# A change to a kernel

A Trainium2 kernel in Tile for eight cores. Each change is traced through the code before it is run; then its result is given, and at the end why.

## The inputs

From the reference program:

~~~python
D_MODEL = 1024
BATCH = 1
SEQ = 2048
DEPTH = 1
DELTA_HEAD_DIM = 128
DELTA_WIDTH = D_MODEL // 2
N_DELTA_HEADS = DELTA_WIDTH // DELTA_HEAD_DIM
SHORT_CONV = 5
CHUNK = 64
POOL_WINDOWS = (2, 4, 8, 16)
N_POOL_GROUPS = len(POOL_WINDOWS)
POOL_WIDTH = D_MODEL - DELTA_WIDTH
POOL_GROUP_DIM = POOL_WIDTH // N_POOL_GROUPS
MIX_WIDTH = DELTA_WIDTH + POOL_WIDTH
IN_COLS = 4 * DELTA_WIDTH + 4 * N_DELTA_HEADS + POOL_WIDTH
N_EXPERTS = 16
EC_CAPACITY = 2
EXPERT_FF = 2 * D_MODEL
RMS_EPS = 1e-6
kernel_name = 'hybrid_deltanet_pool_ecmoe_encoder'
_drawn_inputs = setup_float32
def setup_float32(seed: int = 0) -> dict:
    key = jax.random.key(0)
    ks = jax.random.split(key, 20)
    H = N_DELTA_HEADS
    nrm = lambda k, shape, fan_in: jax.random.normal(k, shape, jnp.float32) * (fan_in ** -0.5)
    gain = lambda k, shape: 1.0 + 0.02 * jax.random.normal(k, shape, jnp.float32)
    def dt_bias(k):
        dt = jnp.exp(jax.random.uniform(k, (DEPTH, H), jnp.float32, math.log(1e-3), math.log(1e-1)))
        return dt + jnp.log(-jnp.expm1(-dt))
    return {
        'x': jax.random.normal(ks[0], (BATCH, SEQ, D_MODEL), jnp.float32),
        'norm_mix_w': gain(ks[1], (DEPTH, D_MODEL)),
        'w_in': nrm(ks[2], (DEPTH, D_MODEL, IN_COLS), D_MODEL),
        'conv_w': nrm(ks[3], (DEPTH, SHORT_CONV, 3 * DELTA_WIDTH), SHORT_CONV),
        'a_log_fwd': jnp.log(jax.random.uniform(ks[4], (DEPTH, H), jnp.float32, 1.0, 16.0)),
        'dt_bias_fwd': dt_bias(ks[5]),
        'a_log_bwd': jnp.log(jax.random.uniform(ks[6], (DEPTH, H), jnp.float32, 1.0, 16.0)),
        'dt_bias_bwd': dt_bias(ks[7]),
        'head_norm_w': gain(ks[8], (DEPTH, DELTA_HEAD_DIM)),
        'pool_w': nrm(ks[9], (DEPTH, N_POOL_GROUPS, POOL_GROUP_DIM, POOL_GROUP_DIM), POOL_GROUP_DIM),
        'pool_scale': gain(ks[10], (DEPTH, POOL_WIDTH)),
        'w_out': nrm(ks[11], (DEPTH, MIX_WIDTH, D_MODEL), MIX_WIDTH),
        'norm_ffn_w': gain(ks[12], (DEPTH, D_MODEL)),
        'router_w': nrm(ks[13], (DEPTH, D_MODEL, N_EXPERTS), D_MODEL),
        'expert_w_gate': nrm(ks[14], (DEPTH, N_EXPERTS, D_MODEL, EXPERT_FF), D_MODEL),
        'expert_w_up': nrm(ks[15], (DEPTH, N_EXPERTS, D_MODEL, EXPERT_FF), D_MODEL),
        'expert_w_down': nrm(ks[16], (DEPTH, N_EXPERTS, EXPERT_FF, D_MODEL), EXPERT_FF),
        'norm_final_w': gain(ks[17], (D_MODEL,)),
    }
def setup_float32(seed=0):
    import zlib
    import numpy as np
    out = dict(_drawn_inputs(seed))
    spreads = {}
    factors = {'norm_mix_w': 3.033,
     'a_log_fwd': 3.184,
     'head_norm_w': 5.873,
     'pool_scale': 4.106,
     'norm_ffn_w': 4.433,
     'norm_final_w': 2.876}
    for name, (base, spread) in spreads.items():
        noise = np.random.default_rng([zlib.crc32(name.encode()), seed]).standard_normal(out[name].shape)
        drawn = base * np.exp(spread * noise) if base else spread * noise
        out[name] = __import__('jax').numpy.asarray(drawn.astype(out[name].dtype))
    for name, factor in factors.items():
        out[name] = (out[name] * factor).astype(out[name].dtype)
    return out
def setup_inputs():
    return {k: jnp.asarray(v).astype(jnp.bfloat16) for k, v in setup_float32(0).items()}
~~~

## The kernel

This version passes the check below. Parts that the changes do not touch are left out, as marked.

~~~python
import numpy as np
from concourse import mybir, bass
BF = mybir.dt.bfloat16
F32 = mybir.dt.float32
H16 = mybir.dt.float16
U32 = mybir.dt.uint32
ALU = mybir.AluOpType
ACT = mybir.ActivationFunctionType
AX = mybir.AxisListType
C8 = ("core_a", "core_b", "hbm")
GROUPS = [list(range(8))]
EPS = 1e-6
OFFSET = 7
NSET = 3
NWA, NWB = 2, 7
def input_shard_spec():
    w = (None, C8, None, None)
    return {"expert_w_gate": w, "expert_w_up": w, "expert_w_down": w}
def _consts():
    i = np.arange(128)
    row, col = i[:, None], i[None, :]
    lev = np.zeros((128, 7, 128), np.float32)
    for n, s in enumerate([1, 2, 4, 8, 16, 32, 64]):
        lev[:, n, :] = ((row // (2 * s)) == (col // (2 * s))) & ((row // s) % 2 == 1) & ((col // s) % 2 == 0)
    halo = np.ones((8, 16, 1), np.float32)
    halo[0, :8] = 0
    halo[7, 8:] = 0
    pw = np.zeros((3, 272, 4, 256), np.float32)
    for v, blk in enumerate((0, 1, 7)):
        for g, w in enumerate((2, 4, 8, 16)):
            lo, hi = w // 2, w - w // 2 - 1
            for j in range(256):
                t = 256 * blk + j
                a, b = max(t - lo, 0), min(t + hi + 1, 2048)
                pw[v, a - 256 * blk + 8:b - 256 * blk + 8, g, j] = 1.0 / (b - a)
                pw[v, j + 8, g, j] -= 1.0
    pw = pw.reshape(3, 272, 1024)
    pos = np.zeros((128, 16, 2), np.float32)
    for c in range(16):
        pos[:, c, 0] = 2 * i + c % 2
        pos[:, c, 1] = c // 2
    rev = np.eye(128)[::-1]
    ij = np.concatenate([np.eye(128), rev], 1)
    misc = np.zeros((128, 256 + 128 + 32 + 896), np.float32)
    misc[:, 0:256] = np.arange(256)[None]
    misc[:, 256:384] = (row < col)
    misc[:, 384:416] = pos.reshape(128, 32)
    misc[:, 416:1312] = lev.reshape(128, 896)
    f = np.zeros((128, 4, 128), np.float32)
    f[:, 0] = rev
    f[:, 1] = row <= col
    f[:, 2] = np.where(col >= row, 1e30, 0.0)
    sgn = np.tile(np.repeat([1.0, -1.0, 1.0, -1.0], 4)[None], (128, 1))
    f[:, 3, 0:16] = sgn
    return dict(ij=ij.astype(np.float16), cf=f.reshape(128, 512).astype(np.float32), halo=halo, pw=pw.astype(np.float16), misc=misc.astype(np.float16))
def kernel(tc, ins, outs):
    nc = tc.nc
    V, S, G, PE = nc.vector, nc.scalar, nc.gpsimd, nc.tensor
    cst = _consts()
    ij_d = nc.inline_tensor(cst["ij"], name="identrev")
    cf_d = nc.inline_tensor(cst["cf"], name="cfmask")
    halo_d = nc.inline_tensor(cst["halo"], name="haloflag")
    pw_d = nc.inline_tensor(cst["pw"], name="poolwin")
    misc_d = nc.inline_tensor(cst["misc"], name="miscc")
    hall_d = nc.dram_tensor("hall", [2048, 1024], H16)
    acc_d = [nc.dram_tensor(f"acc{e}", [2048, 1024], BF) for e in range(2)]
    pid = nc.partition_id()
    dirv = pid // 4
    with tc.sbuf_pool(name="sb", bufs=1) as sb, tc.psum_pool(name="ps", bufs=1) as ps:
        pool_st = tc.sbuf_pool(name="pst", bufs=1, side="right", reuse_waits="tile")
        sst = pool_st.__enter__()
        pool_u = tc.sbuf_pool(name="pu", bufs=1, reuse_waits="tile")
        su = pool_u.__enter__()
        pool_ab = tc.sbuf_pool(name="pab", bufs=1, reuse_waits="tile")
        sab = pool_ab.__enter__()
        pool_a1 = tc.sbuf_pool(name="pa1", bufs=1, reuse_waits="tile")
        sa1 = pool_a1.__enter__()
        Bz, Zz = [], []
        for lst, nm in ((Bz, "Bz"), (Zz, "Zz")):
            for j in range(NSET):
                lst.append(sst.tile([128, 6, 4, 128], H16, name=f"{nm}{j}"))
        S.preload_act_table_set("natural_log_exp_and_others")
        mh = sb.tile([128, 8], F32, name="mh")
        V.memset(mh[:], -0.5)
        epst = sb.tile([128, 1], F32, name="epst")
        V.memset(epst[:], EPS)
        def rsq(ap):
            G.tensor_tensor(out=ap, in0=ap, in1=mh[0:ap.shape[0], 0:ap.shape[1]], op=ALU.pow)
        def rsq_act(ap, n):
            S.activation(out=ap, in_=ap, func=ACT.Ln, scale=1.0 / n, bias=epst[0:ap.shape[0], :])
            S.activation(out=ap, in_=ap, func=ACT.Exp, scale=-0.5)
        def big(shape=(128, 512), dt=F32):
            return ps.tile(list(shape), dt, name="big", tag="big", bufs=5)
        x = ins["x"][0]
        xt = sb.tile([128, 2, 1024], BF, name="xt")
        xv = x[bass.ds(pid * 256, 256), :].rearrange("(i p) d -> p i d", p=128)
        xh = sa1.tile([16, 1024], BF, name="xh")
        ij = sb.tile([128, 256], H16, name="ij")
        ident, rev = ij[:, 0:128], ij[:, 128:256]
        vec = sb.tile([68, 128], BF, name="vec")
        hflag = sb.tile([16, 1], F32, name="hflag")
        nc.sync.dma_start(out=xt[:, 0, :], in_=xv[:, 0, :])
        nc.scalar.dma_start(out=ij[:], in_=ij_d[:, :])
        nc.sync.dma_start(out=xh[0:8, :], in_=x[bass.ds((pid * 256 + 2040) % 2048, 8), :])
        nc.sync.dma_start(out=xh[8:16, :], in_=x[bass.ds((pid * 256 + 256) % 2048, 8), :])
        nc.scalar.dma_start(out=vec[60:68, :], in_=ins["norm_mix_w"].rearrange("o (c p) -> (o c) p", p=128))
        nc.sync.dma_start(out=xt[:, 1, :], in_=xv[:, 1, :])
        nc.scalar.dma_start(out=vec[0:60, :], in_=ins["conv_w"][0].rearrange("s (c p) -> (s c) p", p=128))
        nc.scalar.dma_start(out=hflag[:], in_=halo_d[bass.ds(pid, 1), :, :].rearrange("o p f -> (o p) f"))
        alog = sa1.tile([128, 8], BF, name="alog")
        dtb = sa1.tile([128, 2, 2, 4], BF, name="dtb")
# ... lines 112 to 115 left out
        win = [(su if j >= 4 else sa1 if j < 3 else sab).tile([128, 8, n], BF, name=f"win{j}") for j, n in enumerate((512, 16, 512, 512, 512, 512))]
        wi = ins["w_in"][0].rearrange("(k p) c -> p k c", p=128)
        cols = (512, 2048, 0, 1024, 1536, 2064)
        for j, a in enumerate(cols):
            nc.sync.dma_start(out=win[j][:], in_=wi[:, :, a:a + win[j].shape[2]])
        wk, wab, wq, wv, wz, wu = win
        cf = sb.tile([128, 4, 128], F32, name="cf")
        G.dma_start(out=cf[:].rearrange("p a b -> p (a b)"), in_=cf_d[:, :])
        revf, trif = cf[:, 0, :], cf[:, 1, :]
        for j in range(NSET):
            for t in (Bz[j], Zz[j]):
                G.memset(t[:].rearrange("p l c s -> p (l c s)"), 0.0)
        misc = sb.tile([128, 1312], H16, name="misc")
        G.dma_start(out=misc[:], in_=misc_d[:, :])
        iota, tris, pos = misc[:, 0:256], misc[:, 256:384], misc[:, 384:416]
        lev = misc[:, 416:1312].rearrange("p (l s) -> p l s", l=7)
        vec2 = sb.tile([13, 128], BF, name="vec2")
        G.dma_start(out=vec2[0:8, :], in_=ins["norm_ffn_w"].rearrange("o (c p) -> (o c) p", p=128))
        G.dma_start(out=vec2[8:9, :], in_=ins["head_norm_w"][:, :])
        G.dma_start(out=vec2[9:13, :], in_=ins["pool_scale"].rearrange("o (c p) -> (o c) p", p=128))
        rwt = sb.tile([128, 8, 16], BF, name="rwt")
        poolw = sb.tile([128, 4, 128], BF, name="poolw")
        pwin = su.tile([128, 3, 1024], H16, name="pwin")
        nc.sync.dma_start(out=poolw[:], in_=ins["pool_w"][0].rearrange("g c d -> c g d"))
        edge = (pid + 6) // 7 + pid // 7
        nc.sync.dma_start(out=pwin[:, 0:2, :], in_=pw_d[bass.ds(edge, 1), 0:256, :].rearrange("o (a p) f -> p (o a) f", p=128))
        nc.sync.dma_start(out=pwin[0:16, 2, :], in_=pw_d[bass.ds(edge, 1), 256:272, :].rearrange("o p f -> p (o f)"))
        nc.sync.dma_start(out=rwt[:], in_=ins["router_w"][0].rearrange("(k p) e -> p k e", p=128))
        ones_b = sb.tile([128, 128], H16, name="ones_b")
        V.memset(ones_b[:], 1.0)
        ones_f = sb.tile([128, 128], F32, name="ones_f")
        V.memset(ones_f[:], 1.0)
        ident_b = sb.tile([128, 128], BF, name="ident_b")
        def keep_warm(n):
            warm = big((128, 128))
            for j in range(n):
                PE.matmul(warm[:], lhsT=ones_b[:], rhs=ones_b[:], start=True, stop=True)
        E_ = mybir.EngineType
        man0 = tc.manual_schedule(engines={E_.PE, E_.Activation, E_.DVE})
        man0.__enter__()
        keep_warm(32)
        vecT = sb.tile([128, 68], F32, name="vecT")
        wmix = vecT[:, 60:68]
        diag = sab.tile([128, 60, 128], H16, name="diag")
        def diags(wch):
            for h in range(4):
                for s in range(5):
                    j = 12 * s + 4 * wch + h
                    V.tensor_scalar(out=diag[:, j, :], in0=ident, scalar1=vecT[:, j:j + 1], scalar2=None, op0=ALU.mult)
        junk = sb.tile([128, 1024], BF, name="junk")
        junk2 = sa1.tile([128, 1024], BF, name="junk2")
        ss = sa1.tile([128, 4], F32, name="ss")
        V.memset(ss[:], 1.0)
        xn = sa1.tile([128, 2, 1024], H16, name="xn")
        xnh = sa1.tile([16, 1024], H16, name="xnh")
        xT = su.tile([128, 8, 272], H16, name="xT")
        S.activation(out=junk[:], in_=xt[:, 0, :], func=ACT.Square, accum_out=ss[:, 0:1])
        rsq_act(ss[:, 0:1], 1024)
        V.scalar_tensor_tensor(out=junk2[:], in0=xt[:, 1, :], scalar=1.0, in1=xt[:, 1, :], op0=ALU.mult, op1=ALU.mult, accum_out=ss[:, 1:2])
# ... lines 175 to 179 left out
        S.activation(out=junk[0:16, :], in_=xh[:], func=ACT.Square, accum_out=ss[0:16, 2:3])
        rsq_act(ss[0:16, 2:3], 1024)
        xps = [big((128, 8, 128), H16) for i in range(3)]
        def norm_x(i):
            V.tensor_scalar(out=xn[:, i, :], in0=xt[:, i, :], scalar1=ss[:, i:i + 1], scalar2=None, op0=ALU.mult)
            for k in range(8):
                PE.transpose(xps[i][:, k, :], xn[:, i, 128 * k:128 * k + 128], ident)
        def scale_x(i):
            V.tensor_tensor(out=xT[:, :, 8 + 128 * i:136 + 128 * i], in0=xps[i][:], in1=wmix.unsqueeze(2).broadcast_to([128, 8, 128]), op=ALU.mult)
        norm_x(0)
        norm_x(1)
        V.tensor_tensor(out=ss[0:16, 2:3], in0=ss[0:16, 2:3], in1=hflag[:], op=ALU.mult)
# ... lines 192 to 198 left out
        V.tensor_tensor(out=xT[:, :, 0:8], in0=p[:, :, 0:8], in1=wmix.unsqueeze(2).broadcast_to([128, 8, 8]), op=ALU.mult)
        V.tensor_tensor(out=xT[:, :, 264:272], in0=p[:, :, 8:16], in1=wmix.unsqueeze(2).broadcast_to([128, 8, 8]), op=ALU.mult)
        keep_warm(6)
        Mg = sab.tile([128, 8, 2, 2], F32, name="Mg")
        nea = sa1.tile([128, 8], F32, name="nea")
        sp = sa1.tile([128, 3, 2, 16], F32, name="sp")
        gb = sa1.tile([128, 2, 2, 2, 4], F32, name="gb")
# ... lines 206 to 223 left out
        def gate_beta_rev():
            p = big((128, 2, 2, 4))
            PE.matmul(p[:], lhsT=revf, rhs=gb[:, :, 1], start=True, stop=True)
            for i in range(2):
                V.tensor_copy(Mg[:, 4:8, 1 - i].rearrange("p h w -> p w h"), p[:, i])
        Mk = sab.tile([128, 8, 2, 256], H16, name="Mk")
        Mq = sab.tile([128, 8, 2, 256], H16, name="Mq")
        pr = sab.tile([128, 12, 260], H16, name="pr")
        ssq = sab.tile([128, 2, 2, 4], F32, name="ssq")
        def proj(wch, w, hs):
            for h in hs:
                ct = 4 * wch + h
                p = big((128, 260))
                for k in range(8):
                    PE.matmul(p[:], lhsT=w[:, k, 128 * h:128 * h + 128], rhs=xT[:, k, 6:266], start=(k == 0), stop=(k == 7))
                if h % 2:
                    S.copy(pr[:, ct, :], p[:])
                else:
                    V.tensor_copy(pr[:, ct, :], p[:])
        def conv(wch, i, out):
            p = big()
            for h in range(4):
                ct = 4 * wch + h
                for s in range(5):
                    PE.matmul(p[:, 128 * h:128 * h + 128], lhsT=pr[:, ct, 128 * i + s:128 * i + s + 128], rhs=diag[:, 12 * s + ct, :], start=(s == 0), stop=(s == 4))
            S.activation(out=out, in_=p[:].rearrange("p (h d) -> p h d", h=4), func=ACT.Silu)
        def reverse(Mx, i, eng):
            p = big((128, 4, 128))
            PE.matmul(p[:], lhsT=rev, rhs=Mx[:, 0:4, i, 128:256], start=True, stop=True)
            if eng is S:
                S.copy(Mx[:, 4:8, 1 - i, 128:256], p[:])
            else:
                V.tensor_copy(Mx[:, 4:8, 1 - i, 128:256], p[:])
        sls = {}
        def conv_norm(wch):
            q = 1 if wch == 0 else 0
            for i in range(2):
                t = sab.tile([128, 4, 128], H16, name="sl", bufs=4)
                conv(wch, i, t[:])
                sls[wch, i] = t
                for h in range(4):
                    V.scalar_tensor_tensor(out=junk[:, 128 * h:128 * h + 128], in0=t[:, h, :], scalar=1.0, in1=t[:, h, :], op0=ALU.mult, op1=ALU.mult, accum_out=ssq[:, q, i, h:h + 1])
            sv = ssq[:, q].rearrange("p i h -> p (i h)")
            V.tensor_scalar(out=sv, in0=sv, scalar1=EPS, scalar2=None, op0=ALU.add)
            rsq(sv)
        def scale_t(wch, Mx):
            q = 1 if wch == 0 else 0
            for i in range(2):
                if q:
                    qn = sab.tile([128, 4, 128], H16, name="qn", bufs=2)
# ... lines 274 to 287 left out
        zs = sb.tile([128, 2, 512], H16, name="zs")
        def zproj(i):
            p = big()
            for k in range(8):
                PE.matmul(p[:], lhsT=xT[:, k, 8 + 128 * i:136 + 128 * i], rhs=wz[:, k, :], start=(k == 0), stop=(k == 7))
            zt_ = su.tile([128, 512], F32, name="zt_", bufs=1)
            S.activation(out=zt_[:], in_=p[:], func=ACT.Tanh, scale=0.5)
            V.scalar_tensor_tensor(out=zs[:, i, :], in0=zt_[:], scalar=1.0, in1=p[:], op0=ALU.add, op1=ALU.mult)
# ... lines 296 to 309 left out
        stk = sst.tile([128, 8, 512], H16, name="stk")
        stq = sst.tile([128, 8, 512], H16, name="stq")
        stg = sst.tile([128, 8, 4], F32, name="stg")
        def send(pairs):
            with tc.collective(replica_groups=GROUPS, shared_outs=[d[:] for d, _ in pairs], sems=len(pairs)) as cc:
                for (dst, src), sem in zip(pairs, cc.sems):
                    n = cc.remote_dma_broadcast_einops(dst[:], src[:].rearrange("p s i w -> p s (i w)"), remote_sem=sem, rearrange="R p S f -> S p R f")
                for (dst, src), sem in zip(pairs, cc.sems):
                    cc.wait_inc(sem, n, acquire=[dst[:]])
        send([(stg, Mg), (stk, Mk)])
        conv_norm(0)
# ... lines 321 to 327 left out
        G16 = sb.tile([128, 16, 2], F32, name="G16")
# ... lines 329 to 331 left out
        maskb = sb.tile([128, 128], BF, name="maskb")
# ... lines 333 to 336 left out
        gg = sb.tile([128, 3, 16], F32, name="gg")
        V.tensor_copy(gg[:, 0, :], pg[:, 0, :])
        V.tensor_copy(gg[:, 2, :], pg[:, 1, :])
        V.tensor_tensor(out=gg[:, 1, :], in0=gg[:, 2, :], in1=gg[:, 0, :], op=ALU.subtract)
        eg = sb.tile([128, 3, 16], F32, name="eg")
        S.activation(out=eg[:], in_=gg[:], func=ACT.Exp)
        eg16 = sb.tile([128, 16], H16, name="eg16")
        V.tensor_copy(eg16[:], eg[:, 0, :])
        bw = sb.tile([128, 2, 16], F32, name="bw")
        V.tensor_scalar(out=bw[:, 1, :], in0=G16[:, :, 1], scalar1=-1.0, scalar2=None, op0=ALU.mult)
        V.tensor_tensor(out=bw[:, 0, :], in0=bw[:, 1, :], in1=eg[:, 0, :], op=ALU.mult)
# ... lines 348 to 350 left out
        def rows(gi):
            prow = big((128, 4, 128))
            for c in range(4):
                n = 4 * gi + c
                PE.matmul(prow[:, c, :], lhsT=G16[:, n, 0:1].broadcast_to([128, 128]), rhs=trif, start=True, stop=False)
                PE.matmul(prow[:, c, :], lhsT=ident_b[:], rhs=maskb[:], start=False, stop=True)
            E = sb.tile([128, 4, 128], H16, name="E", bufs=3)
            for c in range(4):
                n = 4 * gi + c
                S.activation(out=E[:, c, :], in_=prow[:, c, :], func=ACT.Exp, scale=-1.0, bias=gg[:, 0, n:n + 1])
            return E
# ... lines 362 to 364 left out
        vecT2 = sb.tile([128, 13], F32, name="vecT2")
        V.tensor_copy(vecT2[:], v2ps[:, 0:13])
        wffn = vecT2[:, 0:8]
        whead = sb.tile([128, 1], F32, name="whead")
        V.tensor_scalar(out=whead[:], in0=vecT2[:, 8:9], scalar1=0.5, scalar2=None, op0=ALU.mult)
        wpool = vecT2[:, 9:13]
        ocT = sb.tile([128, 8, 256], H16, name="ocT")
        ut = su.tile([128, 3, 512], H16, name="ut")
        pd = su.tile([128, 4, 256], H16, name="pd")
        def filler():
# ... lines 375 to 385 left out
            for g in range(4):
                p = big((128, 256))
                for j in range(3):
                    m = 128 if j < 2 else 16
                    PE.matmul(p[:], lhsT=ut[0:m, j, 128 * g:128 * g + 128], rhs=pwin[0:m, j, 256 * g:256 * g + 256], start=(j == 0), stop=(j == 2))
                S.copy(pd[:, g, :], p[:])
                if g % 2:
                    yield
            for g in range(4):
# ... lines 395 to 397 left out
                if g % 2:
                    yield
        pool_a1.__exit__(None, None, None)
        pool_ab.__exit__(None, None, None)
        pool_w = tc.sbuf_pool(name="pw", bufs=1, reuse_waits="tile")
        sw = pool_w.__enter__()
        wout = sw.tile([128, 8, 1024], BF, name="wout")
        pool_c = tc.sbuf_pool(name="pc", bufs=1, side="right", reuse_waits="tile")
        sc = pool_c.__enter__()
        Qg = []
        for gi in range(4):
            t = sc.tile([128, 4, 256], H16, name=f"Qg{gi}")
            for b in range(2):
                nc.sync.dma_start(out=t[:, 2 * b:2 * b + 2, :].rearrange("p i w -> p (i w)"), in_=stq[:].rearrange("p r f -> p (r f)")[:, bass.ds(slot_of[2 * gi + b] * 512, 512)])
            Qg.append(t)
        nc.sync.dma_start(out=wout[:], in_=ins["w_out"][0].rearrange("(k p) c -> p k c", p=128))
        zt = sw.tile([128, 1024], BF, name="zt")
        G.memset(zt[:], 0.0)
        for e in range(2):
            nc.sync.dma_start(out=acc_d[e][:, :].rearrange("(a p) d -> p a d", p=128), in_=zt[:].unsqueeze(1).broadcast_to([128, 16, 1024]))
        wsrc = []
        for e in range(2):
            for f4 in range(4):
                for nm in ("gate", "up"):
                    wsrc.append(ins["expert_w_" + nm][0, e].rearrange("(k p) f -> p k f", p=128)[:, :, 512 * f4:512 * f4 + 512])
            for f4 in range(4):
                wsrc.append(ins["expert_w_down"][0, e].rearrange("(k p) f -> p k f", p=128)[:, 4 * f4:4 * f4 + 4, :])
        wtile = []
        def load_w():
            j = len(wtile)
            if j < 24:
                if j % (NWA + NWB) < NWA:
                    t = sw.tile([128, 4096], BF, name="wt", tag="wt", bufs=NWA)
                else:
                    t = sw2.tile([128, 4096], BF, name="wt2", tag="wt2", bufs=NWB)
                nc.sync.dma_start(out=t[:].rearrange("p (k f) -> p k f", k=8 if j % 12 < 8 else 4), in_=wsrc[j])
                wtile.append(t)
        for j in range(NWA):
            load_w()
        o_all = sb.tile([128, 8, 256], H16, name="o_all")
        def half(ap, l, odd):
            return ap.rearrange("p c (b two s) -> p c b two s", two=2, s=2 ** l)[:, :, :, odd, :]
        res = {}
        def group(gi):
# ... lines 442 to 444 left out
            E = Es[gi]
            Bs, Zs = Bz[gi % NSET], Zz[gi % NSET]
            n0 = 4 * gi
            K, Q = sc.tile([128, 4, 256], H16, name="K", bufs=NSET), Qg[gi]
            for b in range(2):
                V.tensor_copy(K[:, 2 * b:2 * b + 2, :].rearrange("p i w -> p (i w)"), stk[:].rearrange("p r f -> p (r f)")[:, bass.ds(slot_of[2 * gi + b] * 512, 512)])
            kt = lambda c: K[:, c, 0:128]
            kk_ = lambda c: K[:, c, 128:256]
# ... lines 453 to 456 left out
            L = sc.tile([128, 4, 128], H16, name="L", bufs=2)
# ... lines 458 to 460 left out
            T = sc.tile([128, 4, 128], H16, name="T", bufs=NSET)
# ... lines 462 to 469 left out
            TT = sc.tile([128, 4, 128], H16, name="TT", bufs=NSET)
            S.copy(TT[:], pt[:])
            yield
            for l in range(1, 7):
                B, Z = Bs[:, l - 1], Zs[:, l - 1]
# ... lines 475 to 481 left out
                if l < 6:
# ... lines 483 to 491 left out
                    if l == 1:
                        kd = sc.tile([128, 4, 128], H16, name="kd", bufs=NSET)
                        for c in range(4):
                            G.tensor_scalar(out=kd[:, c, :], in0=kk_(c), scalar1=eg[:, 1, n0 + c:n0 + c + 1], scalar2=None, op0=ALU.mult)
                    if l == 2:
                        kw = sc.tile([128, 4, 128], H16, name="kw", bufs=2)
                        for c in range(4):
                            V.tensor_scalar(out=kw[:, c, :], in0=kk_(c), scalar1=bw[:, 0, n0 + c:n0 + c + 1], scalar2=None, op0=ALU.mult)
                    if l == 3:
# ... lines 501 to 504 left out
                        et = sc.tile([128, 4, 128], H16, name="et", bufs=2)
                        S.copy(et[:], pet[:])
                    if l == 4:
# ... lines 508 to 510 left out
                        ER = sc.tile([128, 4, 128], H16, name="ER", bufs=2)
                        S.copy(ER[:], per[:])
                        vb = sc.tile([128, 4, 128], H16, name="vb", bufs=NSET)
                        for c in range(4):
                            V.tensor_scalar(out=vb[:, c, :], in0=Q[:, c, 128:256], scalar1=G16[:, n0 + c, 1:2], scalar2=None, op0=ALU.mult)
                    if l == 5:
# ... lines 517 to 519 left out
                        A = sc.tile([128, 4, 128], H16, name="A", bufs=NSET)
                        V.tensor_tensor(out=A[:], in0=pqk[:], in1=et[:], op=ALU.mult)
                        qe = sc.tile([128, 4, 128], H16, name="qe", bufs=NSET)
# ... lines 523 to 532 left out
            wT = sc.tile([128, 4, 128], H16, name="wT", bufs=NSET)
            S.copy(wT[:], pw[:])
            res[gi] = (TT, wT, kd, vb, A, qe)
        def scan():
            S_b = S_f = None
            for n in range(16):
# ... lines 539 to 543 left out
                p4 = ps.tile([128, 2, 128], F32, name="p4", tag="p4", bufs=2)
                po = ps.tile([128, 128], F32, name="po", tag="po", bufs=1)
# ... lines 546 to 550 left out
                vn = sc.tile([128, 128], H16, name="vn", bufs=2)
# ... lines 552 to 555 left out
                if n < 15:
                    Sn_b = sc.tile([128, 128], H16, name="S_b", bufs=2)
                    Sn_f = sc.tile([128, 128], F32, name="S_f", bufs=2)
                    for t in (Sn_b, Sn_f):
                        if first:
                            V.tensor_copy(t[:], pS)
                        else:
                            V.scalar_tensor_tensor(out=t[:], in0=S_f[:], scalar=eg[:, 2, n:n + 1], in1=pS, op0=ALU.mult, op1=ALU.add)
                dst = o_all[:].rearrange("p r f -> p (r f)")[:, bass.ds(slot_of[n // 2] * 256 + 128 * (n % 2), 128)]
                S.copy(dst, po[:])
                S_b, S_f = Sn_b, Sn_f
                yield True
        live, sg, fl, rnd, nxt = [], scan(), filler(), 0, 0
        done = False
        while not done:
# ... lines 571 to 580 left out
            rnd += 1
        man2.__exit__(None, None, None)
        pool_c.__exit__(None, None, None)
        pool_st.__exit__(None, None, None)
        pool_w2 = tc.sbuf_pool(name="pw2", bufs=1, reuse_waits="tile")
        sw2 = pool_w2.__enter__()
        for j in range(NWB):
            load_w()
        pool_h = tc.sbuf_pool(name="ph", bufs=1, side="right", reuse_waits="tile")
        sh_ = pool_h.__enter__()
        pool_d = tc.sbuf_pool(name="pd", bufs=1, side="right", reuse_waits="tile")
        sc = pool_d.__enter__()
        oo = sc.tile([128, 8, 256], H16, name="oo")
        with tc.collective(replica_groups=GROUPS, shared_outs=[oo[:]], sems=1) as cc:
            (recv,) = cc.sems
            n = cc.remote_dma_broadcast_einops(oo[:], o_all[:], remote_sem=recv, rearrange="R p S f -> S p R f")
            cc.wait_inc(recv, n, acquire=[oo[:]])
        h_t = sh_.tile([128, 2, 1024], F32, name="h_t")
        hn = sh_.tile([128, 2, 1024], H16, name="hn")
        hs = sh_.tile([128, 4], F32, name="hs")
        rwf = sc.tile([128, 8, 16], F32, name="rwf")
        rws = sc.tile([128, 2, 8, 16], BF, name="rws")
        V.tensor_tensor(out=rwf[:], in0=rwt[:], in1=wffn.unsqueeze(2).broadcast_to([128, 8, 16]), op=ALU.mult)
        V.tensor_copy(rws[:, 0], rwf[:])
        V.tensor_tensor(out=rws[:, 1], in0=rwf[:], in1=rws[:, 0], op=ALU.subtract)
        r8 = sc.tile([128, 8], F32, name="r8")
        pos_ = []
        for i in range(2):
# ... lines 609 to 612 left out
            for h in range(4):
                S.activation(out=junk[:, 0:128], in_=p[:, h, :], func=ACT.Square, accum_out=r8[:, 4 * i + h:4 * i + h + 1])
        rsq_act(r8[:], 128)
        pws = {}
        for i in range(2):
            for dh in range(2):
                p = big()
                pws[i, dh] = p
                for k in range(4, 8):
                    PE.matmul(p[:], lhsT=ocT[:, k, 128 * i:128 * i + 128], rhs=wout[:, k, 512 * dh:512 * dh + 512], start=(k == 4), stop=False)
        for i in range(2):
            og = sc.tile([128, 4, 128], H16, name="og", bufs=2)
            for h in range(4):
                V.scalar_tensor_tensor(out=og[:, h, :], in0=pos_[i][:, h, :], scalar=r8[:, 4 * i + h:4 * i + h + 1], in1=zs[:, i, 128 * h:128 * h + 128], op0=ALU.mult, op1=ALU.mult)
            pt = ps.tile([128, 4, 128], H16, name="p4", tag="p4", bufs=2)
# ... lines 628 to 630 left out
        hT = sc.tile([128, 8, 256], H16, name="hT")
        h16 = sc.tile([128, 2, 1024], H16, name="h16")
        lg = sc.tile([128, 2, 16], F32, name="lg")
        mx = sb.tile([128, 4], F32, name="mx")
        for i in range(2):
# ... lines 636 to 641 left out
            pt = ps.tile([128, 8, 128], H16, name="p4", tag="p4", bufs=2)
# ... lines 643 to 653 left out
        V.tensor_reduce(out=mx[:, 0:2], in_=lg[:], axis=AX.X, op=ALU.max)
        for i in range(2):
            V.tensor_scalar(out=lg[:, i, :], in0=lg[:, i, :], scalar1=mx[:, i:i + 1], scalar2=None, op0=ALU.subtract)
            le = sc.tile([128, 16], F32, name="le", bufs=2)
            S.activation(out=le[:], in_=lg[:, i, :], func=ACT.Exp, accum_out=mx[:, 2 + i:3 + i])
        S.activation(out=mx[:, 2:4], in_=mx[:, 2:4], func=ACT.Ln)
        lp = sc.tile([128, 8, 2, 2], F32, name="lp")
        for i in range(2):
            V.tensor_scalar(out=lp[:, :, i, :], in0=lg[:, i, :].rearrange("p (s e) -> p s e", e=2), scalar1=mx[:, 2 + i:3 + i], scalar2=-104.0, op0=ALU.subtract, op1=ALU.max)
        LP = sb.tile([128, 8, 4], F32, name="LP")
        with tc.collective(replica_groups=GROUPS, shared_outs=[LP[:]], sems=1) as cc:
            (recv,) = cc.sems
            n = cc.remote_dma_broadcast_einops(LP[:], lp[:].rearrange("p s i e -> p s (i e)"), remote_sem=recv, rearrange="R p S f -> S p R f")
            cc.wait_inc(recv, n, acquire=[LP[:]])
        hv = hall_d[:, :].rearrange("(q two) d -> q (two d)", two=2)
        with tc.collective(replica_groups=GROUPS, shared_outs=[hv], sems=1) as cc:
            (recv,) = cc.sems
            n = cc.remote_dma_broadcast_einops(hv, hn[:].rearrange("p i d -> p (i d)"), remote_sem=recv, repeat="R p f -> S (R p) f")
            cc.wait_inc(recv, n, acquire=[hv])
        Lc = LP[:].rearrange("p r (i e) -> p (r i) e", e=2)
        lo = sc.tile([128, 2], F32, name="lo")
        V.memset(lo[:], -104.0)
        thr = sc.tile([128, 2, 32], F32, name="thr")
        cmp = sc.tile([128, 16, 2, 32], H16, name="cmp")
        ge = sc.tile([128, 2, 32], F32, name="ge")
        js = sc.tile([128, 2], F32, name="js")
# ... lines 680 to 693 left out
        hi = sc.tile([128, 2], F32, name="hi")
        V.tensor_scalar(out=hi[:], in0=lo[:], scalar1=step, scalar2=None, op0=ALU.add)
        mm = sc.tile([128, 2, 2, 16], H16, name="mm")
        for e in range(2):
            V.tensor_scalar(out=mm[:, 0, e, :], in0=Lc[:, :, e], scalar1=hi[:, e:e + 1], scalar2=None, op0=ALU.is_ge)
            V.tensor_scalar(out=mm[:, 1, e, :], in0=Lc[:, :, e], scalar1=lo[:, e:e + 1], scalar2=None, op0=ALU.is_ge)
        V.tensor_tensor(out=mm[:, 1], in0=mm[:, 1], in1=mm[:, 0], op=ALU.subtract)
        pc = big((128, 128))
        mmf = mm[:].rearrange("p a e c -> p (a e c)")
        PE.matmul(pc[:, 0:64], lhsT=tris, rhs=mmf, start=True, stop=True)
        PE.matmul(pc[:, 64:128], lhsT=ones_b[:], rhs=mmf, start=True, stop=True)
        tot = sc.tile([128, 4, 16], F32, name="tot")
        cum = sc.tile([128, 4, 16], F32, name="cum")
        zero = sc.tile([128, 16], F32, name="zero")
        V.memset(zero[:], 0.0)
        V.tensor_copy(tot[:].rearrange("p a c -> p (a c)"), pc[:, 64:128])
        for a in range(4):
            V.tensor_tensor_scan(out=cum[:, a, :], data0=tot[:, a, :], data1=zero[:], initial=0.0, op0=ALU.add, op1=ALU.add)
        sl_ = sc.tile([128, 4, 16], F32, name="slot4")
        V.tensor_tensor(out=sl_[:], in0=cum[:], in1=tot[:], op=ALU.subtract)
        V.tensor_tensor(out=sl_[:].rearrange("p a c -> p (a c)"), in0=pc[:, 0:64], in1=sl_[:].rearrange("p a c -> p (a c)"), op=ALU.add)
        for e in range(2):
            V.tensor_scalar(out=sl_[:, 2 + e, :], in0=sl_[:, 2 + e, :], scalar1=cum[:, e, 15:16], scalar2=None, op0=ALU.add)
        V.tensor_scalar(out=sl_[:], in0=sl_[:], scalar1=-1000.0, scalar2=None, op0=ALU.add)
        V.tensor_tensor(out=sl_[:], in0=sl_[:], in1=mm[:].rearrange("p a e c -> p (a e) c"), op=ALU.mult)
        slot = sc.tile([128, 2, 16], F32, name="slot")
        V.tensor_tensor(out=slot[:], in0=sl_[:, 0:2, :], in1=sl_[:, 2:4, :], op=ALU.add)
        V.tensor_scalar(out=slot[:], in0=slot[:], scalar1=1000.0, scalar2=None, op0=ALU.add)
        gp = sc.tile([128, 2, 16], F32, name="gp")
        S.activation(out=gp[:], in_=Lc.rearrange("p c e -> p e c"), func=ACT.Exp)
        vals = sc.tile([128, 2, 16, 4], H16, name="vals")
        for e in range(2):
            V.tensor_copy(vals[:, e, :, 0:2], pos.rearrange("p (c two) -> p c two", two=2))
        V.tensor_copy(vals[:, :, :, 2], gp[:])
        V.tensor_tensor(out=vals[:, :, :, 3], in0=gp[:], in1=vals[:, :, :, 2], op=ALU.subtract)
        idx = sb.tile([128, 4], U32, name="idx")
        gate = sb.tile([128, 4], F32, name="gate")
        for e in range(2):
            oh = sc.tile([128, 16, 256], H16, name="oh")
            for c in range(16):
                V.tensor_scalar(out=oh[:, c, :], in0=iota, scalar1=slot[:, e, c:c + 1], scalar2=None, op0=ALU.is_equal)
            for s in range(2):
                j = 2 * e + s
                pi = big((128, 4))
                for c in range(16):
                    PE.matmul(pi[:, 0:4], lhsT=oh[:, c, 128 * s:128 * s + 128], rhs=vals[:, e, c, :], start=(c == 0), stop=(c == 15))
                iv = sc.tile([128, 4], F32, name="iv", bufs=2)
                V.tensor_copy(iv[:], pi[:, 0:4])
                V.scalar_tensor_tensor(out=idx[:, j:j + 1], in0=iv[:, 1:2], scalar=256.0, in1=iv[:, 0:1], op0=ALU.mult, op1=ALU.add)
                V.tensor_tensor(out=gate[:, j:j + 1], in0=iv[:, 2:3], in1=iv[:, 3:4], op=ALU.add)
        pool_d.__exit__(None, None, None)
        pool_e = tc.sbuf_pool(name="pe", bufs=1, side="right")
        se = pool_e.__enter__()
        wfin = se.tile([128, 1024], BF, name="wfin")
        nc.scalar.dma_start(out=wfin[:], in_=ins["norm_final_w"][None, :].partition_broadcast(128))
        for e in range(2):
            xsT = se.tile([128, 8, 256], H16, name="xsT", bufs=1)
            for s in range(2):
                xs = se.tile([128, 1024], H16, name="xs", bufs=2)
                G.indirect_dma_start(out=xs[:], out_offset=None, in_=hall_d[:, :], in_offset=bass.IndirectOffsetOnAxis(ap=idx[:, 2 * e + s:2 * e + s + 1], axis=0))
                pt = big((128, 8, 128), H16)
                for k in range(8):
                    PE.transpose(pt[:, k, :], xs[:, 128 * k:128 * k + 128], ident)
                V.tensor_tensor(out=xsT[:, :, 128 * s:128 * s + 128], in0=pt[:], in1=wffn.unsqueeze(2).broadcast_to([128, 8, 128]), op=ALU.mult)
            hh = se.tile([128, 16, 256], BF, name="hh", bufs=1)
            for f4 in range(4):
                wg = wtile[12 * e + 2 * f4][:].rearrange("p (k f) -> p k f", k=8)
                wu = wtile[12 * e + 2 * f4 + 1][:].rearrange("p (k f) -> p k f", k=8)
                for fo in range(4):
                    f = 4 * f4 + fo
                    pgt = big((128, 256))
                    for k in range(8):
                        PE.matmul(pgt[:], lhsT=wg[:, k, 128 * fo:128 * fo + 128], rhs=xsT[:, k, :], start=(k == 0), stop=(k == 7))
                    pu = big((128, 256))
                    for k in range(8):
                        PE.matmul(pu[:], lhsT=wu[:, k, 128 * fo:128 * fo + 128], rhs=xsT[:, k, :], start=(k == 0), stop=(k == 7))
                    sg = se.tile([128, 256], BF, name="sg", bufs=2)
                    S.activation(out=sg[:], in_=pgt[:], func=ACT.Silu)
                    V.tensor_tensor(out=hh[:, f, :], in0=pu[:], in1=sg[:], op=ALU.mult)
                load_w()
                load_w()
            for s in range(2):
                y = se.tile([128, 1024], BF, name="y", bufs=2)
                for dh in range(2):
                    py = big()
                    for f in range(16):
                        PE.matmul(py[:], lhsT=hh[:, f, 128 * s:128 * s + 128], rhs=wtile[12 * e + 8 + f // 4][:, 1024 * (f % 4) + 512 * dh:1024 * (f % 4) + 512 * dh + 512], start=(f == 0), stop=(f == 15))
                    V.tensor_scalar(out=y[:, 512 * dh:512 * dh + 512], in0=py[:], scalar1=gate[:, 2 * e + s:2 * e + s + 1], scalar2=None, op0=ALU.mult)
                G.indirect_dma_start(out=acc_d[e][:, :], out_offset=bass.IndirectOffsetOnAxis(ap=idx[:, 2 * e + s:2 * e + s + 1], axis=0), in_=y[:], in_offset=None)
            for j in range(4):
                load_w()
            mo = se.tile([128, 2048], BF, name=f"mo{e}")
            av_ = acc_d[e][:, :].rearrange("(q two) d -> q (two d)", two=2)
            with tc.collective(replica_groups=GROUPS, shared_outs=[mo[:]], shared_ins=[av_], sems=1) as cc:
                (recv,) = cc.sems
                n = cc.remote_dma_broadcast_einops(mo[:], av_, remote_sem=recv, reduce="R (S p) f -> S p f", op=ALU.add)
                cc.wait_inc(recv, n, acquire=[mo[:]], acquire_for_writing=[av_])
            V.tensor_tensor(out=h_t[:].rearrange("p i d -> p (i d)"), in0=h_t[:].rearrange("p i d -> p (i d)"), in1=mo[:], op=ALU.add)
        fo_ = se.tile([128, 2, 1024], BF, name="fo")
        for i in range(2):
            S.activation(out=junk[:], in_=h_t[:, i, :], func=ACT.Square, accum_out=hs[:, 2 + i:3 + i])
            V.tensor_scalar(out=hs[:, 2 + i:3 + i], in0=hs[:, 2 + i:3 + i], scalar1=1.0 / 1024, scalar2=EPS, op0=ALU.mult, op1=ALU.add)
            rsq(hs[:, 2 + i:3 + i])
            V.scalar_tensor_tensor(out=fo_[:, i, :], in0=h_t[:, i, :], scalar=hs[:, 2 + i:3 + i], in1=wfin[:], op0=ALU.mult, op1=ALU.mult)
        pool_w2.__exit__(None, None, None)
        pool_w.__exit__(None, None, None)
        pool_w = tc.sbuf_pool(name="pf", bufs=1)
        fin = pool_w.__enter__().tile([128, 8, 2048], BF, name="fin")
        with tc.collective(replica_groups=GROUPS, shared_outs=[fin[:]], sems=1) as cc:
            (recv,) = cc.sems
            n = cc.remote_dma_broadcast_einops(fin[:], fo_[:].rearrange("p i d -> p (i d)"), remote_sem=recv, repeat="R p f -> S p R f")
            cc.wait_inc(recv, n, acquire=[fin[:]])
        nc.sync.dma_start(out=outs[0][0].rearrange("(r i p) d -> p (r i) d", i=2, p=128), in_=fin[:].rearrange("p r (i d) -> p (r i) d", i=2))
        pool_e.__exit__(None, None, None)
        pool_h.__exit__(None, None, None)
        pool_w.__exit__(None, None, None)
        pool_u.__exit__(None, None, None)
~~~

## The check

Each version is built for the chip and then run in the instruction-level simulator with its race detector on. The run must end, and the outputs must be finite and agree with the reference within bounds. A version can fail by a data race, a semaphore race, a deadlock, NaN or inf, wrong values, a read of memory that it has not written, or a refusal by the build. The simulator fills memory that was never written with NaN and refuses most reads of bytes that still belong to an earlier tile. Tile gives a tile its slot at its first write; tiles of one tag take their slots in the order in which the code first writes them, while other ready work may be reordered; a deadlock over slots is found when the kernel is built.

## Change 1, to the kernel above

~~~diff
--- before.py
+++ after.py
@@ -1,5 +1,6 @@
 import numpy as np
 from concourse import mybir, bass
+from concourse.libnrt import PhysicalAddress, get_dma_mask_from_physical, logical_to_physical_core_id
 BF = mybir.dt.bfloat16
 F32 = mybir.dt.float32
 H16 = mybir.dt.float16
@@ -35,6 +36,7 @@
                 pw[v, a - 256 * blk + 8:b - 256 * blk + 8, g, j] = 1.0 / (b - a)
                 pw[v, j + 8, g, j] -= 1.0
     pw = pw.reshape(3, 272, 1024)
+    base = np.tile(256.0 * np.arange(8).reshape(8, 1, 1), (1, 128, 1))
     pos = np.zeros((128, 16, 2), np.float32)
     for c in range(16):
         pos[:, c, 0] = 2 * i + c % 2
@@ -52,7 +54,7 @@
     f[:, 2] = np.where(col >= row, 1e30, 0.0)
     sgn = np.tile(np.repeat([1.0, -1.0, 1.0, -1.0], 4)[None], (128, 1))
     f[:, 3, 0:16] = sgn
-    return dict(ij=ij.astype(np.float16), cf=f.reshape(128, 512).astype(np.float32), halo=halo, pw=pw.astype(np.float16), misc=misc.astype(np.float16))
+    return dict(ij=ij.astype(np.float16), cf=f.reshape(128, 512).astype(np.float32), halo=halo, base=base.astype(np.float32), pw=pw.astype(np.float16), misc=misc.astype(np.float16))
 def kernel(tc, ins, outs):
     nc = tc.nc
     V, S, G, PE = nc.vector, nc.scalar, nc.gpsimd, nc.tensor
@@ -60,17 +62,18 @@
     ij_d = nc.inline_tensor(cst["ij"], name="identrev")
     cf_d = nc.inline_tensor(cst["cf"], name="cfmask")
     halo_d = nc.inline_tensor(cst["halo"], name="haloflag")
+    base_d = nc.inline_tensor(cst["base"], name="tokbase")
     pw_d = nc.inline_tensor(cst["pw"], name="poolwin")
     misc_d = nc.inline_tensor(cst["misc"], name="miscc")
     hall_d = nc.dram_tensor("hall", [2048, 1024], H16)
-    acc_d = [nc.dram_tensor(f"acc{e}", [2048, 1024], BF) for e in range(2)]
+    acc_d = nc.dram_tensor("acc", [2048, 1024], BF)
     pid = nc.partition_id()
     dirv = pid // 4
     with tc.sbuf_pool(name="sb", bufs=1) as sb, tc.psum_pool(name="ps", bufs=1) as ps:
+        pool_u = tc.sbuf_pool(name="pu", bufs=1, side="right", reuse_waits="tile")
+        su = pool_u.__enter__()
         pool_st = tc.sbuf_pool(name="pst", bufs=1, side="right", reuse_waits="tile")
         sst = pool_st.__enter__()
-        pool_u = tc.sbuf_pool(name="pu", bufs=1, reuse_waits="tile")
-        su = pool_u.__enter__()
         pool_ab = tc.sbuf_pool(name="pab", bufs=1, reuse_waits="tile")
         sab = pool_ab.__enter__()
         pool_a1 = tc.sbuf_pool(name="pa1", bufs=1, reuse_waits="tile")
@@ -129,6 +132,8 @@
         G.dma_start(out=misc[:], in_=misc_d[:, :])
         iota, tris, pos = misc[:, 0:256], misc[:, 256:384], misc[:, 384:416]
         lev = misc[:, 416:1312].rearrange("p (l s) -> p l s", l=7)
+        base = sb.tile([128, 1], F32, name="base")
+        G.dma_start(out=base[:], in_=base_d[bass.ds(pid, 1), :, :].rearrange("o p f -> (o p) f"))
         vec2 = sb.tile([13, 128], BF, name="vec2")
         G.dma_start(out=vec2[0:8, :], in_=ins["norm_ffn_w"].rearrange("o (c p) -> (o c) p", p=128))
         G.dma_start(out=vec2[8:9, :], in_=ins["head_norm_w"][:, :])
@@ -413,8 +418,7 @@
         nc.sync.dma_start(out=wout[:], in_=ins["w_out"][0].rearrange("(k p) c -> p k c", p=128))
         zt = sw.tile([128, 1024], BF, name="zt")
         G.memset(zt[:], 0.0)
-        for e in range(2):
-            nc.sync.dma_start(out=acc_d[e][:, :].rearrange("(a p) d -> p a d", p=128), in_=zt[:].unsqueeze(1).broadcast_to([128, 16, 1024]))
+        nc.sync.dma_start(out=acc_d[:, :].rearrange("(a p) d -> p a d", p=128), in_=zt[:].unsqueeze(1).broadcast_to([128, 16, 1024]))
         wsrc = []
         for e in range(2):
             for f4 in range(4):
@@ -582,6 +586,7 @@
         man2.__exit__(None, None, None)
         pool_c.__exit__(None, None, None)
         pool_st.__exit__(None, None, None)
+        pool_u.__exit__(None, None, None)
         pool_w2 = tc.sbuf_pool(name="pw2", bufs=1, reuse_waits="tile")
         sw2 = pool_w2.__enter__()
         for j in range(NWB):
@@ -728,6 +733,8 @@
         V.tensor_tensor(out=vals[:, :, :, 3], in0=gp[:], in1=vals[:, :, :, 2], op=ALU.subtract)
         idx = sb.tile([128, 4], U32, name="idx")
         gate = sb.tile([128, 4], F32, name="gate")
+        tid = sb.tile([128, 2], F32, name="tid")
+        tall = sb.tile([128, 8, 2], F32, name="tall")
         for e in range(2):
             oh = sc.tile([128, 16, 256], H16, name="oh")
             for c in range(16):
@@ -739,8 +746,14 @@
                     PE.matmul(pi[:, 0:4], lhsT=oh[:, c, 128 * s:128 * s + 128], rhs=vals[:, e, c, :], start=(c == 0), stop=(c == 15))
                 iv = sc.tile([128, 4], F32, name="iv", bufs=2)
                 V.tensor_copy(iv[:], pi[:, 0:4])
+                if e:
+                    V.scalar_tensor_tensor(out=tid[:, s:s + 1], in0=iv[:, 1:2], scalar=256.0, in1=iv[:, 0:1], op0=ALU.mult, op1=ALU.add)
                 V.scalar_tensor_tensor(out=idx[:, j:j + 1], in0=iv[:, 1:2], scalar=256.0, in1=iv[:, 0:1], op0=ALU.mult, op1=ALU.add)
                 V.tensor_tensor(out=gate[:, j:j + 1], in0=iv[:, 2:3], in1=iv[:, 3:4], op=ALU.add)
+        with tc.collective(replica_groups=GROUPS, shared_outs=[tall[:]], sems=1) as cc:
+            (recv,) = cc.sems
+            n = cc.remote_dma_broadcast_einops(tall[:], tid[:], remote_sem=recv, repeat="R p f -> S p R f")
+            cc.wait_inc(recv, n, acquire=[tall[:]])
         pool_d.__exit__(None, None, None)
         pool_e = tc.sbuf_pool(name="pe", bufs=1, side="right")
         se = pool_e.__enter__()
@@ -772,39 +785,81 @@
                     V.tensor_tensor(out=hh[:, f, :], in0=pu[:], in1=sg[:], op=ALU.mult)
                 load_w()
                 load_w()
+            if e:
+                break
             for s in range(2):
-                y = se.tile([128, 1024], BF, name="y", bufs=2)
+                y = se.tile([128, 1024], BF, name="y", bufs=1)
                 for dh in range(2):
                     py = big()
                     for f in range(16):
                         PE.matmul(py[:], lhsT=hh[:, f, 128 * s:128 * s + 128], rhs=wtile[12 * e + 8 + f // 4][:, 1024 * (f % 4) + 512 * dh:1024 * (f % 4) + 512 * dh + 512], start=(f == 0), stop=(f == 15))
                     V.tensor_scalar(out=y[:, 512 * dh:512 * dh + 512], in0=py[:], scalar1=gate[:, 2 * e + s:2 * e + s + 1], scalar2=None, op0=ALU.mult)
-                G.indirect_dma_start(out=acc_d[e][:, :], out_offset=bass.IndirectOffsetOnAxis(ap=idx[:, 2 * e + s:2 * e + s + 1], axis=0), in_=y[:], in_offset=None)
+                G.indirect_dma_start(out=acc_d[:, :], out_offset=bass.IndirectOffsetOnAxis(ap=idx[:, 2 * e + s:2 * e + s + 1], axis=0), in_=y[:], in_offset=None)
             for j in range(4):
                 load_w()
-            mo = se.tile([128, 2048], BF, name=f"mo{e}")
-            av_ = acc_d[e][:, :].rearrange("(q two) d -> q (two d)", two=2)
+            mo = se.tile([128, 2048], BF, name="mo")
+            av_ = acc_d[:, :].rearrange("(q two) d -> q (two d)", two=2)
             with tc.collective(replica_groups=GROUPS, shared_outs=[mo[:]], shared_ins=[av_], sems=1) as cc:
                 (recv,) = cc.sems
                 n = cc.remote_dma_broadcast_einops(mo[:], av_, remote_sem=recv, reduce="R (S p) f -> S p f", op=ALU.add)
                 cc.wait_inc(recv, n, acquire=[mo[:]], acquire_for_writing=[av_])
             V.tensor_tensor(out=h_t[:].rearrange("p i d -> p (i d)"), in0=h_t[:].rearrange("p i d -> p (i d)"), in1=mo[:], op=ALU.add)
-        fo_ = se.tile([128, 2, 1024], BF, name="fo")
-        for i in range(2):
-            S.activation(out=junk[:], in_=h_t[:, i, :], func=ACT.Square, accum_out=hs[:, 2 + i:3 + i])
-            V.tensor_scalar(out=hs[:, 2 + i:3 + i], in0=hs[:, 2 + i:3 + i], scalar1=1.0 / 1024, scalar2=EPS, op0=ALU.mult, op1=ALU.add)
-            rsq(hs[:, 2 + i:3 + i])
-            V.scalar_tensor_tensor(out=fo_[:, i, :], in0=h_t[:, i, :], scalar=hs[:, 2 + i:3 + i], in1=wfin[:], op0=ALU.mult, op1=ALU.mult)
+        V.tensor_scalar(out=tall[:], in0=tall[:], scalar1=base[:], scalar2=None, op0=ALU.subtract)
+        mine = se.tile([128, 8, 2, 256], BF, name="mine")
+        for r in range(8):
+            for s in range(2):
+                V.tensor_scalar(out=mine[:, r, s, :], in0=iota, scalar1=tall[:, r, s:s + 1], scalar2=None, op0=ALU.is_equal)
+        S.preload_act_table_set("natural_log_exp_and_others")
+        yp = [se.tile([128, 512], BF, name=f"yp{j}") for j in range(4)]
+        ya = [se.tile([128, 8, 512], BF, name=f"ya{j}") for j in range(4)]
+        for j in range(4):
+            dh, s = j // 2, j % 2
+            py = big()
+            for f in range(16):
+                PE.matmul(py[:], lhsT=hh[:, f, 128 * s:128 * s + 128], rhs=wtile[20 + f // 4][:, 1024 * (f % 4) + 512 * dh:1024 * (f % 4) + 512 * dh + 512], start=(f == 0), stop=(f == 15))
+            V.tensor_scalar(out=yp[j][:], in0=py[:], scalar1=gate[:, 2 + s:3 + s], scalar2=None, op0=ALU.mult)
+        with tc.collective(replica_groups=GROUPS, shared_outs=[t[:] for t in ya], sems=4) as cc:
+            for j in range(4):
+                n = cc.remote_dma_broadcast_einops(ya[j][:], yp[j][:], remote_sem=cc.sems[j], repeat="R p f -> S p R f")
+            for j in range(4):
+                cc.wait_inc(cc.sems[j], n, acquire=[ya[j][:]])
         pool_w2.__exit__(None, None, None)
         pool_w.__exit__(None, None, None)
-        pool_w = tc.sbuf_pool(name="pf", bufs=1)
-        fin = pool_w.__enter__().tile([128, 8, 2048], BF, name="fin")
-        with tc.collective(replica_groups=GROUPS, shared_outs=[fin[:]], sems=1) as cc:
-            (recv,) = cc.sems
-            n = cc.remote_dma_broadcast_einops(fin[:], fo_[:].rearrange("p i d -> p (i d)"), remote_sem=recv, repeat="R p f -> S p R f")
-            cc.wait_inc(recv, n, acquire=[fin[:]])
-        nc.sync.dma_start(out=outs[0][0].rearrange("(r i p) d -> p (r i) d", i=2, p=128), in_=fin[:].rearrange("p r (i d) -> p (r i) d", i=2))
+        pool_f = tc.sbuf_pool(name="pf", bufs=1)
+        fin = pool_f.__enter__().tile([128, 2, 7, 1024], BF, name="fin")
+        fo_ = se.tile([128, 2, 1024], BF, name="fo")
+        sq = se.tile([128, 2, 2], F32, name="sq")
+        for dh in range(2):
+            for i in range(2):
+                p = big()
+                for s in range(2):
+                    for r in range(8):
+                        PE.matmul(p[:], lhsT=mine[:, r, s, 128 * i:128 * i + 128], rhs=ya[2 * dh + s][:, r, :], start=(s + r == 0), stop=(s + r == 8))
+                hv_ = h_t[:, i, 512 * dh:512 * dh + 512]
+                V.tensor_tensor(out=hv_, in0=p[:], in1=hv_, op=ALU.add)
+                S.activation(out=junk[:, 0:512], in_=hv_, func=ACT.Square, accum_out=sq[:, i, dh:dh + 1])
+        for i in range(2):
+            V.tensor_tensor(out=sq[:, i, 0:1], in0=sq[:, i, 0:1], in1=sq[:, i, 1:2], op=ALU.add)
+            rsq_act(sq[:, i, 0:1], 1024)
+            V.scalar_tensor_tensor(out=fo_[:, i, :], in0=h_t[:, i, :], scalar=sq[:, i, 0:1], in1=wfin[:], op0=ALU.mult, op1=ALU.mult)
+        ov = outs[0][0].rearrange("(r i p) d -> p r i d", i=2, p=128)
+        with tc.collective(replica_groups=GROUPS, shared_outs=[fin[:]], sems=2) as cc:
+            for i in range(2):
+                for arm in tc.SwitchCoreId([E_.Pool], n=128):
+                    rank = arm.logical % 8
+                    chip = arm.logical - rank
+                    if rank:
+                        dst = logical_to_physical_core_id(chip)
+                        pa = PhysicalAddress.from_phys(dst)
+                        cc.remote_dma(fin[:, i, rank - 1, :], fo_[:, i, :], remote_sem=cc.sems[i], pid=pa.pnc, routing_id=pa.rid, dma_engine_mask=get_dma_mask_from_physical(arm.pa.phys, dst))
+                    else:
+                        if i == 0:
+                            cc.wait_entry_barrier(synchronizes=[fin[:]])
+                        n = sum(bin(get_dma_mask_from_physical(logical_to_physical_core_id(chip + r), arm.pa.phys)).count("1") for r in range(1, 8))
+                        cc.wait_inc(cc.sems[i], n, acquire=[fin[:, i]])
+        for i in range(2):
+            nc.sync.dma_start(out=ov[:, 0, i, :], in_=fo_[:, i, :])
+            nc.sync.dma_start(out=ov[:, 1:8, i, :], in_=fin[:, i])
         pool_e.__exit__(None, None, None)
         pool_h.__exit__(None, None, None)
-        pool_w.__exit__(None, None, None)
-        pool_u.__exit__(None, None, None)
+        pool_f.__exit__(None, None, None)
~~~

### Trace

1. The hunks in order.
   - An import of physical-core helpers.
   - Constant `base`, [8,128,1], holding 256·rank.
   - One `acc_d` instead of two.
   - `pool_u` moves to the right side below `pool_st` and exits after it.
   - New `sb` tiles `base`, `tid`, `tall`.
   - One zeroing DMA instead of two.
   - `tid` is written for e=1, and a broadcast fills `tall`.
   - The e=1 trip breaks after the gate/up loop, and `y` drops to one buffer.
   - New `mine`, `yp0..3`, `ya0..3`, with four broadcasts on four semaphores.
   - `fin` becomes [128,2,7,1024], gathered on rank 0 only. Output is written in four DMAs.

2. Pool nesting. The right side opens u, st, then c. The exits run `pool_c`, `pool_st`, `pool_u`, which is last in, first out. On the left, w opens after a1 and ab exit, w2 follows w, and `pool_f` opens after both exit. Last readers of u tiles (`xT`, `wz`, `wu`, `zt_`, `ut`, `pd`, `pwin`) are projections and `filler`. The printed `filler` and `zproj` are defined before the exit and the scan loop comes before it. The loop's body is left out, so the final filler trip cannot be seen. After the exit no printed line names a u tile: `wu` is rebound to `wtile[...]` before its expert use.

3. Is there space at the end? The `pe` bytes are: wfin 2048, xsT 4096, xs 4096, hh 8192, sg 1024, y 2048, mo 4096, mine 8192, yp 4096, ya 32768, fo 4096, sq 32. That sums to 74784. The h pool has 8192+4096+32 = 12320. On the left, w is 16384+2048+16384 = 34816 and w2 is 57344. The printed `sb` tiles sum to about 29216 with 32-byte padding. The total is 208480 against about 208 KiB usable (as the Trainium skill's SBUF page gives it), so about 4.3 KB remain. `fo` and `sq` are created after w2 and w have left, but are counted in the `pe` bytes. At the end, fin's 28672 replaces 92160. No overflow is shown.

4. Weight loading with the break. Nine loads precede the experts. Trip e=0 adds 8 and then 4, giving 21. Trip e=1 adds j=21,22 after f4=0 and j=23 after f4=1. Load 23 reuses the slot of 14, which is the gate tile of f4=1 and has just been read. The down tiles `wtile[20 + f // 4]`, 20..23, are therefore all loaded. `hh` after the break is the e=1 tile, with all 16 f slices written.

5. Is one accumulator still ordered? It is zeroed once, receives two scatters for e=0 through `idx` columns 0 and 1, and is then read by the reduce collective with `shared_ins=[av_]`. Nothing writes it afterwards. Token indices of one expert are distinct slots, so there are no duplicate rows. One `y` buffer means the second s trip waits for the first scatter, a dependency only on the past.

6. Token identity. `tid[:, s]` is 256·iv1+iv0, the same expression as `idx`, kept in F32. For token 2047 it is 7·256+255, which is exact. `tall[p, r, s]` then holds the e=1 expert's token of slot 128s+p on core r. `base` is the rank's 256·pid, loaded on G before use. After subtraction, the token 256·pid+5 becomes 5 and `iota` 5 matches; tokens of other cores fall outside 0..255 and match nothing. `mine` writes all 8×2×256 entries of exact 0 or 1.

7. Combine matmul. `lhsT=mine[:, r, s, 128i:128i+128]` is [slot, token], and `rhs=ya[2*dh+s][:, r, :]` is [slot, 512], so the output is [token, 512 columns] in one bank. Flags: the first trip s=0,r=0 has start. A middle trip s=0,r=7 sums to 7 and has neither. s=1,r=6 also sums to 7. s=1,r=7 gives 8 and stops. No other pair sums to 0 or 8. Producer indexing `dh, s = j // 2, j % 2` gives j = 2dh+s, which matches, and gate column `2 + s` is the e=1 gate.

8. Row order of `h_t`: row i·128+p of the core's 256 tokens, while `mine` columns 128i.. are local tokens in the same order. `mo` for e=0 uses the earlier views, with partition q holding two rows of acc. Does that disagree? The ids are built as position `2*i + c % 2` plus 256·(c//2), that is local id 2p+i for partition p and half i. Local row i·128+p is thus id 2p+i in that numbering, so column 128i+p of `mine` would select id 128i+p instead.

9. Step 8 needs the columns checked exactly. `pos[:, c, 0] = 2*i + c % 2`, with c = 2r+half: the candidate at partition p, half i of core r gets id 256r+2p+i. `hall_d` is stored through `(q two)`, from `hn` flattened as (i d), so acc row 256r+2p+i is half i of partition p, consistent with these ids. Physical token 256r+128i+p is loaded into partition p, half i by `xv`. The e=1 path takes the lhsT column block 128i, so PSUM partition p of half i receives the token with id offset 128i+p, which is partition (128i+p)//2, half (128i+p)%2. For i=0, p=5 the row added belongs to id 5: partition 2, half 1, true token 130. The row updated is token 5.

10. Could something permute it back? `iota` is `np.arange(256)` unpermuted, `base` only subtracts 256·rank, and `tid` carries the interleaved id unchanged. `ov` uses `(r i p)`, so `fo_[p, i]` goes out as token 128i+p. Nothing printed maps 2p+i to 128i+p. Only id 0 (p=0,i=0) and id 255 (p=127,i=1) agree. Every other selected token of the odd experts has its contribution added to the wrong token.

11. Remaining transport. On ranks 1..7 no arm writes `fin`, yet every core issues `in_=fin[:, i]`. Whether those reads are refused, or those outputs compared, no printed line decides. Rank 0 receives seven slots, waits on one semaphore per half, and sums the senders' mask bits. The four `ya` broadcasts have their own semaphores, so no two transfers share a count. `rsq_act` gets [128,1] views and the new PSUM operands are one per VectorE instruction.

12. Weighing. The misplacement in steps 9 and 10 is certain on every schedule and finite: half the experts' output lands on the wrong rows, far beyond rounding. The unwritten `fin` on other ranks is a possible earlier refusal, but it rests on unseen simulator behaviour. The forecast is wrong values, with a refused read as second candidate.

Verdict before the run: it gives wrong values (chance of passing: 7 in 100).

### Result

The version read memory that it had not written, or went out of bounds.

~~~text
concourse.bass_interp.WorkerFailure: Worker process crashed during simulation: 2 (exit code 1), 3 (exit code 1), 4 (exit code 1), 6 (exit code 1)
Worker 2 raised RuntimeError: Attempt to read data for sbuf tensor fin_3496 (id: 299) accessed memory that's potentially conflicting with
- wout_831 (line 409, id: 75)
(The other workers' errors are in this exception's `raised`, and on stderr.)
~~~

## Trying a fix

Step 11 found it: workers 2, 3, 4 and 6 are ranks without a write of `fin`; worker 2's `fin_3496` (id 299) still lies over `wout_831` (line 409, id 75). Every core needs defined bytes before the sends. Steps 9 and 10 hold too, so the `mine` columns are mended.

~~~diff
--- before.py
+++ after.py
@@ -828,4 +828,5 @@
         pool_f = tc.sbuf_pool(name="pf", bufs=1)
         fin = pool_f.__enter__().tile([128, 2, 7, 1024], BF, name="fin")
+        G.memset(fin[:].rearrange("p i r d -> p (i r d)"), 0.0)
         fo_ = se.tile([128, 2, 1024], BF, name="fo")
         sq = se.tile([128, 2, 2], F32, name="sq")
@@ -835,5 +836,5 @@
                 for s in range(2):
                     for r in range(8):
-                        PE.matmul(p[:], lhsT=mine[:, r, s, 128 * i:128 * i + 128], rhs=ya[2 * dh + s][:, r, :], start=(s + r == 0), stop=(s + r == 8))
+                        PE.matmul(p[:], lhsT=mine[:, r, s, :].rearrange("p (t two) -> p t two", two=2)[:, :, i], rhs=ya[2 * dh + s][:, r, :], start=(s + r == 0), stop=(s + r == 8))
                 hv_ = h_t[:, i, 512 * dh:512 * dh + 512]
                 V.tensor_tensor(out=hv_, in0=p[:], in1=hv_, op=ALU.add)
~~~

The memset gives every rank a local write of `fin` before the output DMAs, and `shared_outs` orders rank 0's memset before the peers' writes. Columns 2t+i now match partition t, half i of `h_t`. No space is added. The main risk is a comparison of all ranks' outputs: ranks 1 to 7 would then store zeros in place of gathered rows. A smaller one is the stepped stationary operand. Chance of passing: 66 in 100.

The patched version passed the check.

The pass confirms that both edits together satisfy the check; neither was run alone, so the `mine` edit is not proven, and the patched version was not run on a chip. The memset cures the undefined read. "Every core needs defined bytes" is false: rank 0 has peers' writes. Having ranks 1 to 7 skip the output DMAs would also remove the read, but nothing printed says whether the check accepts outputs that those ranks leave unwritten. They now store zeros, so the memset makes the read defined without bringing the gathered rows: only rank 0 holds the full output, and the pass shows that the check accepts this. Rank 0's senders gain a wait for the memset.

## Why change 1 failed

The rule comes from the check's statement: most reads of bytes that still belong to an earlier tile are refused. The join's padded count orders the read on ranks 1 to 7 but brings no data. Before the change, the broadcast with `repeat="R p f -> S p R f"` filled all of `fin` on every core, so the same kind of output DMA read received rows everywhere.

On a chip, by the code, ranks 1 to 7 of the failing version would send stale bytes of earlier tiles as rows of `outs[0]`. Whether anyone uses those copies is not printed, so the harm is unclear; not run.

The trace in hindsight. Step 11 had the fault and left it open: "Whether those reads are refused, or those outputs compared, no printed line decides." The check's own text decides the first half, and steps 2 and 3 already had `pool_f` replacing w and w2, so the bytes were known to be old. Step 12 then called this "unseen simulator behaviour" and ranked it second, although the read precedes any comparison of outputs.

Steps 8 to 10 named a second fault that holds by the code: ids run 2p+i while `mine` columns were used as 128i+p. The patched version takes column 2t+i for partition t of half i. No run shows its effect alone.

Step 4's count holds: nine loads plus 8 plus 4 is 21, so e=1 begins at index 21, with loads 21 and 22 in f4=0 and 23 in f4=1.

To carry over. When an all-core gather becomes a gather to one rank, check every later reader of the receive buffer on the other ranks: a count padded at the join orders the read but writes nothing.
